# Two-layer conditioned trunk: gated convolution, then bidirectional state-space mixing

A Trainium2 kernel in Tile, and a series of changes to it. Each change is traced through the code, then its result is given.

The kernel carries a 1024-channel residual for 640 tokens as eight `[P, NT]` tiles `x[k]`, and its scale, shift and gain vectors come from the `ada` products. Layer 0 is a gated convolution block; layer 1 runs four groups `g` through `phase_x`, `phase_bc`, `phase_z` and `phase_b`, with `out2` adding the groups' outputs to the residual and a closing loop handling group 3. Weights are streamed by `split_w`, which loads `wf` and splits it into `wh` and `wl`, so that `dense_all` sums three float32r products in PSUM. ScalarE does the activations, VectorE and GpSimd the elementwise work, and TensorE the products, column sums and transposes. Tracked tile dependences order writers and readers, while tags with a fixed number of slots make a later tile wait until an earlier one is released.

## The inputs

The reference program's inputs, by name, type and shape:

~~~text
x_prompt: float32 [1, 128, 1024]
x_sample: float32 [1, 512, 1024]
state_fwd: float32 [1, 1, 32, 64, 128]
state_bwd: float32 [1, 1, 32, 64, 128]
c: float32 [1, 1024]
c_ctx: float32 [1024]
ada_w: float32 [2, 1024, 3072]
ada_b: float32 [2, 3072]
norm_g: float32 [2, 1024]
conv_w_in: float32 [1, 1024, 6144]
conv_b_in: float32 [1, 6144]
conv_w_dw: float32 [1, 31, 2048]
conv_b_dw: float32 [1, 2048]
conv_ln_g: float32 [1, 2048]
conv_ln_b: float32 [1, 2048]
conv_w_out: float32 [1, 2048, 1024]
ssd_w_in: float32 [1, 1024, 5184]
ssd_w_conv: float32 [1, 5, 3072]
ssd_b_conv: float32 [1, 3072]
ssd_dt_bias_f: float32 [1, 32]
ssd_dt_bias_b: float32 [1, 32]
ssd_a_log_f: float32 [1, 32]
ssd_a_log_b: float32 [1, 32]
ssd_d: float32 [1, 32]
ssd_norm_g: float32 [1, 2048]
ssd_w_out: float32 [1, 2048, 1024]
final_norm_g: float32 [1024]
~~~

## The kernel

This version passes the check below. Parts that the changes do not touch are left out, as marked.

~~~python
from contextlib import ExitStack
import concourse.bass as bass
import concourse.tile as tile
from concourse import mybir
from concourse._compat import with_exitstack
F32 = mybir.dt.float32
F32R = mybir.dt.float32r
I32 = mybir.dt.int32
AF = mybir.ActivationFunctionType
ALU = mybir.AluOpType
P = 128
NT = 640
NP = 128
HN = 320
KD = 8
EPS = 1e-6
CK = 31
NH = 32
NG = 4
PW = 642
_C = {}
_n = 0
for _name, _w in (
    ("ng0", 8), ("ng1", 8), ("fg", 8), ("ada_b", 48), ("cond", 16), ("w_c", 24 * 5), ("b_c", 24),
    ("sn_g", 16), ("dtb", 1), ("alog", 1), ("sel", 2), ("eye", 128), ("d", 32),
):
    _C[_name] = (_n, _n + _w)
    _n += _w
NCST = _n
# ... lines 30 to 34 left out
def trunk(ctx: ExitStack, tc: tile.TileContext, a: dict):
    nc = tc.nc
    PSUM = bass.MemoryType.PSUM
    gp = ctx.enter_context(tc.tile_pool(name="gp", bufs=1))
    dr = ctx.enter_context(tc.tile_pool(name="dr", bufs=1, space=bass.MemoryType.DRAM))
    V, S, G, T = nc.vector, nc.scalar, nc.gpsimd, nc.tensor
    cst = gp.tile([P, NCST], F32, name="cst")
    nc.sync.dma_start(out=cst, in_=a["cst"][:, 0:NCST])
    cst0 = []
    def c(name, i=0, n=1):
        o = _C[name][0] + i
        if o >= NCST:
            return cst0[0][:, o - NCST : o - NCST + n]
        return cst[:, o : o + n]
    eye = c("eye", 0, 128)
    ones = gp.tile([P, P], F32, name="ones")
    V.memset(ones, 1.0)
    junk = gp.tile([P, 1], F32, name="junk1")
    epsb = gp.tile([P, 1], F32, name="epsb")
    V.memset(epsb, EPS)
    x = []
    for k in range(KD):
        x.append(gp.tile([P, NT], F32, name=f"x{k}"))
    def split_w(src, n, sub, pool=gp, bufs=(2, 3, 3)):
        wf = pool.tile([P, 1024], F32, tag="wf", bufs=bufs[0], name="wf")
        nc.sync.dma_start(out=wf[:, :n], in_=src)
        wh = pool.tile([P, 1024], F32R, tag="wh", bufs=bufs[1], name="wh")
        S.copy(out=wh[:, :n], in_=wf[:, :n])
        wl = pool.tile([P, 1024], F32R, tag="wl", bufs=bufs[2], name="wl")
        sub.tensor_sub(out=wl[:, :n], in0=wf[:, :n], in1=wh[:, :n].bitcast(F32))
        return wh, wl
    ap_ctx = ctx.enter_context(ExitStack())
    ap = ap_ctx.enter_context(tc.tile_pool(name="ap", bufs=1))
    scz = ap.tile([P, KD, 32], F32, name="scz")
    V.memset(scz, 0.0)
    S.activation(out=scz[:, :, 0:2], in_=c("cond", 0, 16).rearrange("p (k c) -> p k c", c=2), func=AF.Silu)
    S.activation(out=junk, in_=scz[:, 0, 0:1], func=AF.Sqrt, scale=0.0, bias=epsb)
    mod = [gp.tile([P, 12, 2, 2], F32, name=f"mod{l}") for l in range(2)]
    def shift(l, k, cd):
        return mod[l][:, k, 0, cd : cd + 1]
    def gain(l, m, cd):
        return mod[l][:, 8 + m // 2, m % 2, cd : cd + 1]
    def ada_load(l, b, wtile, nk):
        ws = []
        for k0 in range(0, KD, nk):
            w = wtile("wa")
            nc.sync.dma_start(out=w[:, 0 : nk * 256], in_=a["w_ada"][12 * l + b, :, k0 * 256 : (k0 + nk) * 256])
            ws += [w[:, k * 256 : k * 256 + 256] for k in range(nk)]
        return l, b, ws
    def ada_products(ws, ps):
        for k, w in enumerate(ws):
            q = k % 4 * 32
            T.matmul(ps[q : q + 32, 0:256], lhsT=scz[:, k, :], rhs=w, start=k < 4, stop=k >= 4)
        row = ap.tile([P, 256], F32, tag="ada_row", bufs=2, name="ada_row")
        S.copy(out=row, in_=ps[:, 0:256])
        return row
    def ada_turn(row, ps):
        for j in range(2):
            T.matmul(ps[:, 2 * j : 2 * j + 2], lhsT=row[:, j * 128 : j * 128 + 128], rhs=c("sel", 0, 2), start=True, stop=True)
    def ada_bias(l, b, ps, act=False):
        if act:
            for j in range(2):
                S.activation(out=mod[l][:, b, j], in_=ps[:, 2 * j : 2 * j + 2], func=AF.Identity, bias=c("ada_b", 24 * l + 2 * b + j))
        else:
            V.tensor_tensor(out=mod[l][:, b], in0=ps.rearrange("p (j c) -> p j c", c=2), in1=c("ada_b", 24 * l + 2 * b, 2).unsqueeze(2).broadcast_to([P, 2, 2]), op=ALU.add)
    def ada_block(l, b, ws, ps):
        ada_turn(ada_products(ws, ps), ps[:, 256:260])
        ada_bias(l, b, ps[:, 256:260])
    gsc = [gp.tile([P, KD, 2], F32, name=f"gsc{l}") for l in range(2)]
    def ada_scale(l, k):
        S.activation(out=gsc[l][:, k, :], in_=mod[l][:, k, 1], func=AF.Identity, scale=c(f"ng{l}", k), bias=c(f"ng{l}", k))
    EVEN = ((0, HN, 0), (HN, NT, 0))
    ODD = ((0, 384, 0), (384, NT, 128))
    def dense(ps, wh, wl, wcol, hi, lo, first, last, banks=EVEN):
        ws, wls = wh[:, wcol : wcol + 128], wl[:, wcol : wcol + 128]
        for n, (w, h) in enumerate(((ws, hi), (wls, hi), (ws, lo))):
            for b, (t0, t1, at) in enumerate(banks):
                T.matmul(ps[:, b, at : at + t1 - t0], lhsT=w, rhs=h[:, t0:t1], start=first and n == 0, stop=last and n == 2)
    def dense_all(ps, wh, wl, tiles, wofs, banks=EVEN):
        nk = len(tiles)
        for b, (t0, t1, at) in enumerate(banks):
            for k, (hi, lo) in enumerate(tiles):
                ws, wls = wh[:, wofs[k] : wofs[k] + 128], wl[:, wofs[k] : wofs[k] + 128]
                for n, (w, t) in enumerate(((ws, hi), (ws, lo), (wls, hi))):
                    T.matmul(ps[:, b, at : at + t1 - t0], lhsT=w, rhs=t[:, t0:t1], start=k == 0 and n == 0, stop=k == nk - 1 and n == 2)
    SEGS = ((0, slice(0, 64)), (1, slice(64, HN)))
    def halves(t):
        return t.rearrange("p (b n) -> p b n", b=2)
    def gated_residual(l, m, ps):
        for cd, sl in SEGS:
            xv = halves(x[m])[:, :, sl]
            V.scalar_tensor_tensor(out=xv, in0=ps[:, :, sl], scalar=gain(l, m, cd), in1=xv, op0=ALU.mult, op1=ALU.add)
    FIVE = tuple((ch * 128, 128) for ch in range(5))
    def column_sums(ps, tiles, parts=FIVE):
        for i, (t0, nt) in enumerate(parts):
            for n, t in enumerate(tiles):
                last = T.matmul(ps[0:nt, i : i + 1], lhsT=t[:, t0 : t0 + nt], rhs=ones[:, 0:1], start=n == 0, stop=n == len(tiles) - 1)
        return last
    def spread(ps, col, parts=FIVE):
        for i, (t0, nt) in enumerate(parts):
            last = T.matmul(ps[:, t0 : t0 + nt], lhsT=col[0:nt, i : i + 1].broadcast_to([nt, P]), rhs=eye[0:nt, 0:nt], start=True, stop=True)
        return ps[:, 0 : parts[-1][0] + parts[-1][1]], last
    QN = 160
    def quarter_sums(ps, t, first, last):
        for q in range(4):
            T.matmul(ps[q * 32 : q * 32 + 32, :], lhsT=ones[:, 0:32], rhs=t[:, q * QN : q * QN + QN], start=first, stop=last)
    def quarter_rstd(ps, n, rqt):
        r = rqt("rq")
        S.activation(out=r, in_=ps, func=AF.Sqrt, scale=1.0 / n, bias=epsb)
        V.reciprocal(out=r, in_=r)
        return r
    def quarter_spread(ps, r):
        for q in range(4):
            T.matmul(ps[:, q // 2, q % 2 * QN : q % 2 * QN + QN], lhsT=eye[:, 32 * q : 32 * q + 1].broadcast_to([P, P]), rhs=r, start=True, stop=True)
        return ps[:, :, 0:HN]
    def hbuf(name, dt=F32R):
        return gp.tile([P, NT], dt, tag="hT", bufs=16, name=name)
    def modulate(l, k, t, o, sub=V, act=False):
        hi, lo = hbuf("h_hi"), hbuf("h_lo")
        for cd, sl in SEGS:
            tv = halves(t)[:, :, sl]
            ov, hv = (halves(z)[:, :, sl] if l == 0 else halves(z[:, 0:NP] if cd == 0 else z[:, NP:NT]) for z in (o, hi))
            sc, sh = gsc[l][:, k, cd : cd + 1], shift(l, k, cd)
            S.activation(out=hv, in_=tv, func=AF.Identity, scale=sc, bias=sh)
            if act:
                S.activation(out=ov, in_=tv, func=AF.Identity, scale=sc, bias=sh)
            else:
                V.tensor_scalar(out=ov, in0=tv, scalar1=sc, scalar2=sh, op0=ALU.mult, op1=ALU.add)
        sub.tensor_sub(out=lo, in0=o, in1=hi.bitcast(F32))
        return hi, lo
    def keep_order(begun):
        prev = {}
        for ins in nc.cur_bb.bb.instructions[begun:]:
            e = str(ins.engine)
            if e in prev:
                tc.add_manual_dep(ins, prev[e], mybir.DependencyInfo(mybir.DependencyClass.NoSync, mybir.DependencyReason.DATA), reason="order")
            prev[e] = ins.name
# ... lines 172 to 174 left out
    pp = ctx.enter_context(tc.tile_pool(name="l0ps", bufs=1, space=PSUM))
    def mm(name):
        return pp.tile([P, 2, 512], F32, tag="mm", bufs=2, name=name)
    tm_ctx = ctx.enter_context(ExitStack())
    tmp = tm_ctx.enter_context(tc.tile_pool(name="tm", bufs=1))
    cst0.append(tmp.tile([P, NCST0], F32, name="cst0"))
    px_ctx = ExitStack()
    px = px_ctx.enter_context(tc.tile_pool(name="xps", bufs=1, space=PSUM))
    with tc.tile_pool(name="sp", bufs=1) as sp, tc.tile_pool(name="sps", bufs=1, space=PSUM) as sps:
        def stt(name):
            return sp.tile([P, NT], F32, tag="st", bufs=11, name=name)
        def wat(name):
            return sp.tile([P, 1024], F32, tag="wa", bufs=12, name=name)
        def ada(k):
            ada_block(*ada_load(0, k, wat, 4), sps.tile([P, 512], F32, tag="ada", bufs=2, name="ada"))
            ada_scale(0, k)
        def product(k, xr):
            h.append(modulate(0, k, xr[k], stt("modo"), V, k % 2 == 1))
            for (g, ps), (wh, wl) in zip(first, wfirst):
                dense(ps, wh, wl, k * 128, *h[k], k == 0, k == 7)
        for k in range(KD):
            nc.sync.dma_start(out=x[k], in_=a["x"][:, k, :])
        rps = px.tile([P, 2, 512], F32, tag="x", bufs=1, name="rps")
        with tc.high_priority(offset=1000):
# ... lines 199 to 202 left out
            pr0 = quarter_spread(rps, quarter_rstd(rps[:, 0, 320:480], 1024, lambda name: sp.tile([P, QN], F32, name=name)))
# ... lines 204 to 210 left out
        first = [(16, mm("u16_")), (0, mm("u0_")), (17, px.tile([P, 2, 512], F32, tag="x", bufs=1, name="u17_"))]
# ... lines 212 to 219 left out
    with tc.tile_pool(name="l0", bufs=1) as lp:
        def cs(name, dt=F32):
            return lp.tile([P, NT], dt, tag="cs", bufs=32, name=name)
        ssum = lp.tile([P, 2, QN], F32, name="ssum")
        LAG = 10
        Z_AT = {5: (0,), 10: (1,), 13: (2,), 14: (3, 4), 15: (5, 6)}
        Z_END = list(range(7, 16))
# ... lines 227 to 230 left out
        def z_more(n):
            for _ in range(min(n, len(Z_END))):
                z_tile(Z_END.pop(0))
        ahead = []
        def in_tile(mt):
            while len(ahead) < 2 and order:
                m = order.pop(0)
                ahead.append((m, split_w(a["w_in1"][m], 1024, G)))
            m, (wh, wl) = ahead.pop(0)
            assert m == mt
            ps = mm(f"u{mt}_")
            dense_all(ps, wh, wl, h, [k * 128 for k in range(KD)])
            return ps
        cv = [None] * 16
        eb = []
        for i in range(3):
            t = lp.tile([P, 2, 30], F32, name=f"eb{i}")
            G.memset(t, 0.0)
            eb.append(t)
        def sigmoid(i, psg):
            sg = tmp.tile([P, NT], F32, tag="tm", bufs=2, name="sg")
            S.activation(out=halves(sg), in_=psg[:, :, 0:HN], func=AF.Sigmoid, bias=c("b_in", 16 + i))
            return sg
        def gate(i, sg, psa):
            v = tmp.tile([P, NT], F32, tag="v", bufs=4, name="v")
            V.scalar_tensor_tensor(out=halves(v), in0=psa[:, :, 0:HN], scalar=c("b_in", i), in1=halves(sg), op0=ALU.add, op1=ALU.mult)
            return i, v
        def w_dw(i, tap):
            return c("w_dw", i * CK + tap)
        def rows(t):
            return t.rearrange("p (r w) -> p r w", w=64)
        def conv(items, npool, final=False):
            order = sorted((t for t in range(CK) if t != 15), key=lambda t: -abs(t - 15))
            late, taps = order[:npool], order[npool:]
            accs = [cvp.tile([P, 1024], F32, tag="cva", bufs=2, name="cva")[:, 0:NT] for _ in items]
# ... lines 266 to 274 left out
            for (i, v), acc in zip(items, accs):
# ... lines 276 to 285 left out
                pr = lp.tile([P, 2, 15, 15], F32, tag="pr", bufs=1, name="seam")
# ... lines 287 to 292 left out
                for tap in late:
                    d = tap - 15
                    lo, hi = max(0, -d), min(64, 64 - d)
                    tp = lp.tile([P, 10, 52], F32, tag="tp", bufs=3, name="tp")
# ... lines 297 to 306 left out
        def ln_sums(i, ps):
            sq = tmp.tile([P, NT], F32, tag="tm", bufs=2, name="sq")
            S.activation(out=sq, in_=cv[i], func=AF.Square)
            for t, s in ((cv[i], 0), (sq, QN)):
                quarter_sums(ps[:, s : s + QN], t, True, True)
            if i:
                V.tensor_add(out=ssum, in0=ssum, in1=ps[:, 0 : 2 * QN].rearrange("p (a n) -> p a n", a=2))
            else:
                V.tensor_copy(out=ssum, in_=ps[:, 0 : 2 * QN].rearrange("p (a n) -> p a n", a=2))
        sz = [None] * 16
        def side(i):
            ps = mm("side")
            row = None
            if loaded:
                l, b, ws = loaded.pop(0)
                row = ada_products(ws, ps[:, 0, :])
            if i >= 0:
                ln_sums(i, ps[:, 1, :])
            if late:
                loaded.append(ada_load(*late.pop(0), cst_w, 2))
            return row and (l, b, row)
        def turned(sd, ps):
            if sd:
                l, b, row = sd
                ada_turn(row, ps[:, 0, HN : HN + 4])
                return lambda: ada_bias(l, b, ps[:, 0, HN : HN + 4])
            return lambda: None
        def gated(i):
            psg = in_tile(16 + i)
            sg = sigmoid(i, psg)
            sd = side(i - 6)
            psa = in_tile(i)
            bias = turned(sd, psa)
            item = gate(i, sg, psa)
            bias()
            return item
        def z_tile(j):
            ps = in_tile(32 + j)
            sz[j] = cs(f"sz{j}")
            S.activation(out=halves(sz[j]), in_=ps[:, :, 0:HN], func=AF.Silu, bias=c("b_in", 32 + j))
        def cst_w(name):
            return cs(name)
# ... lines 349 to 352 left out
        cvp = pa_ctx.enter_context(tc.tile_pool(name="cvps", bufs=1, space=PSUM))
# ... lines 354 to 371 left out
        def w_out1(depth):
            while len(wahead) < depth and worder:
                wahead.append(split_w(*worder.pop(0), G if len(worder) > 21 else V))
        def w_next():
            w_out1(2)
            return wahead.pop(0)
        z_more(1)
        pst = cvp.tile([P, 1024], F32, tag="cva", bufs=2, name="pst").rearrange("p (a n) -> p a n", a=2)
        for i in range(LAG, 16):
            sq = tmp.tile([P, NT], F32, tag="tm", bufs=2, name="sq")
# ... lines 382 to 387 left out
        mr = lp.tile([P, 2, QN], F32, name="mr")
        todo = []
        def then(ins):
            if todo:
                tc.add_manual_dep(ins.ins, todo[-1].ins.name, mybir.DependencyInfo(mybir.DependencyClass.NoSync, mybir.DependencyReason.DATA), reason="order")
            todo.append(ins)
        with tc.high_priority(offset=1000):
# ... lines 395 to 397 left out
            msq = lp.tile([P, QN], F32, name="msq")
# ... lines 399 to 403 left out
            mu = tmp.tile([P, NT], F32, tag="tm", bufs=2, name="mu")
            rl = tmp.tile([P, NT], F32, tag="tm", bufs=2, name="rl")
            pmr = [cvp.tile([P, 1024], F32, tag="cva", bufs=2, name="pmr").rearrange("p (b n) -> p b n", b=2) for _ in range(2)]
# ... lines 407 to 412 left out
        def normalise(i):
            t = cvp.tile([P, 1024], F32, tag="cva", bufs=2, name="cn")[:, 0:NT]
            then(V.tensor_sub(out=t, in0=cv[i], in1=mu))
            then(V.tensor_mul(out=t, in0=t, in1=rl))
            S.activation(out=t, in_=t, func=AF.Silu, scale=c("ln_g", i), bias=c("ln_b", i))
            scaled.append(t)
        def gate_z(i):
            then(V.tensor_mul(out=sz[i], in0=scaled[i], in1=sz[i]))
            hi = cs("y_hi", F32R) if i < 9 else hbuf("y_hi")
            S.copy(out=hi, in_=sz[i])
            lo = cs("y_lo", F32R)
            G.tensor_sub(out=lo, in0=sz[i], in1=hi.bitcast(F32))
            yh.append(hi)
            yl.append(lo)
# ... lines 427 to 436 left out
        def mo(name):
            return cvp.tile([P, 1024], F32, tag="cva", bufs=2, name=name).rearrange("p (b n) -> p b n", b=2)
# ... lines 439 to 441 left out
        for pi, (m0, nm) in enumerate(((0, 3), (3, 3), (6, 2))):
# ... lines 443 to 451 left out
            for j in range(nm):
# ... lines 453 to 458 left out
                elif m < 6:
                    V.tensor_add(out=acc, in0=acc, in1=sq)
                else:
                    sqs.append(sq)
        wfirst = [split_w(a["w_dt"], 1024, V), split_w(a["w_xbc"][0], 1024, V)]
        pgs = []
        def gates(n):
            for _ in range(n):
                if not pgs or len(pgs[-1][1]) == 2:
                    pgs.append((mo("ada"), []))
                l, b, ws = loaded.pop(0)
                pgs[-1][1].append((l, b, ada_products(ws, pgs[-1][0][:, len(pgs[-1][1]), :])))
        rps = mm("rps")
        gates(2)
        quarter_sums(rps[:, 0, HN : HN + QN], acc, True, False)
        for n, sq in enumerate(sqs):
            quarter_sums(rps[:, 0, HN : HN + QN], sq, False, n == 1)
        gates(2)
        rs1 = quarter_spread(rps, quarter_rstd(rps[:, 0, HN : HN + QN], 1024, lambda name: lp.tile([P, QN], F32, name=name)))
        for ps, blocks in pgs:
            for n, (l, b, row) in enumerate(blocks):
                ada_turn(row, ps[:, n, 256:260])
                ada_bias(l, b, ps[:, n, 256:260])
        first = [mm("dt"), mm("xs")]
        h = []
        xr = []
        for k in range(KD):
            xr.append(cs("xr"))
            V.tensor_mul(out=halves(xr[k]), in0=halves(x[k]), in1=rs1)
            h.append(modulate(1, k, xr[k], cs("modo"), V, k % 2 == 1))
            for ps, (wh, wl) in zip(first, wfirst):
                dense(ps, wh, wl, k * 128, *h[k], k == 0, k == 7, ODD)
    tm_ctx.close()
    ap_ctx.close()
    l1_ctx = ctx.enter_context(ExitStack())
    lp = l1_ctx.enter_context(tc.tile_pool(name="l1", bufs=1))
    if True:
        def t2k(name):
            return lp.tile([P, 656], F32, tag="xs", bufs=3, name=name)
        def tnt(name):
            return t2k(name)[:, 0:NT]
        def in_tile(name, src):
            ps = mm(name)
            wh, wl = split_w(src, 1024, V)
            dense_all(ps, wh, wl, h, [k * 128 for k in range(KD)], ODD)
            return ps
        up = []
        for i in range(2):
            t = lp.tile([P, 646], F32, name=f"up{i}")
            G.memset(t[:, 0:2], 0.0)
            G.memset(t[:, 130:132], 0.0)
            G.memset(t[:, 644:646], 0.0)
            up.append(t)
        nup = [0]
        def evacuate(ps):
            u = up[nup[0] % 2]
            nup[0] += 1
            S.copy(out=u[:, 2:130], in_=ps[:, 0, 0:NP])
            S.copy(out=halves(u[:, 132:644]), in_=ps[:, :, 128:384])
            return u
        msk = lp.tile([P, P], I32, name="msk")
        nc.sync.dma_start(out=msk, in_=a["msk"])
        colt = [lp.tile([P, 5, P], F32, name=f"cols{n}") for n in (1, 2)]
        cols1, cols2 = ([t[:, ch, :] for ch in range(5)] for t in colt)
        decb = lp.tile([P, P, 3], F32, name="decb")
        acd = dr.tile([P, 384], F32, name="acd")
        decd = dr.tile([P, 3], F32, name="decd")
        def at(back, ch, h):
            return 64 * back + 32 * (ch // 3) + h, ch % 3 * 128
        def tr(name):
            return lp.tile([P, NT], F32, tag="yhl", bufs=8, name=name)[:, 0:384]
        def chunks(t):
            return t.rearrange("p (c l) -> p c l", l=128)
        xr, rp, e, q, t, u, v, one = (tr(n) for n in ("xr", "rp", "e", "q", "t", "u", "v", "one"))
        G.memset(xr, 0.0)
        G.memset(one, 1.0)
        G.memset(chunks(one)[0:64, :, 0:1], 0.0)
        G.memset(chunks(one)[64:128, :, 127:128], 0.0)
        with tc.high_priority(offset=1000):
            an = lp.tile([P, 1], F32, name="an")
            S.activation(out=an, in_=c("alog"), func=AF.Exp)
            pdt = first[0]
            for r in (0, 64):
                S.activation(out=xr[r : r + 32, :], in_=pdt[r : r + 32, 0, 0:384], func=AF.Identity, bias=c("dtb")[r : r + 32, :])
                V.tensor_scalar(out=xr[r + 32 : r + 64, 0:256], in0=pdt[r + 32 : r + 64, 1, 128:384], scalar1=c("dtb")[r + 32 : r + 64, :], scalar2=None, op0=ALU.add)
        first[1] = evacuate(first[1])
        pa_ctx.close()
        pq = ctx.enter_context(tc.tile_pool(name="l1ps", bufs=1, space=PSUM))
        with tc.high_priority(offset=1000):
            V.scalar_tensor_tensor(out=e, in0=xr, scalar=-1.0, in1=xr, op0=ALU.mult, op1=ALU.min)
            S.activation(out=e, in_=e, func=AF.Exp)
            V.tensor_scalar(out=rp, in0=xr, scalar1=0.0, scalar2=None, op0=ALU.max)
            S.activation(out=v, in_=rp, func=AF.Exp, scale=-1.0)
            V.tensor_scalar(out=q, in0=e, scalar1=2.0, scalar2=None, op0=ALU.add)
            V.reciprocal(out=q, in_=q)
            V.tensor_mul(out=t, in0=e, in1=q)
            V.tensor_mul(out=t, in0=t, in1=t)
            V.tensor_scalar(out=u, in0=t, scalar1=1.0 / 17, scalar2=None, op0=ALU.mult)
            for n in (15, 13, 11, 9, 7, 5, 3):
                V.scalar_tensor_tensor(out=u, in0=u, scalar=1.0 / n, in1=t, op0=ALU.add, op1=ALU.mult)
            V.tensor_scalar(out=u, in0=u, scalar1=1.0, scalar2=2.0, op0=ALU.add, op1=ALU.mult)
            V.tensor_mul(out=q, in0=q, in1=u)
            V.tensor_mul(out=v, in0=v, in1=q)
# ... lines 562 to 564 left out
            V.tensor_add(out=e, in0=e, in1=rp)
            V.tensor_scalar(out=q, in0=e, scalar1=an, scalar2=-1.0, op0=ALU.mult, op1=ALU.mult)
            ac = rp
            V.tensor_tensor_scan(out=ac[0:64, :], data0=one[0:64, :], data1=q[0:64, :], initial=0.0, op0=ALU.mult, op1=ALU.add)
# ... lines 569 to 578 left out
            de = lp.tile([P, 3], F32, name="de")
# ... lines 580 to 583 left out
            for n, z in enumerate((v, ea, t, e)):
                pt = pq.tile([P, 512], F32, tag="b", bufs=3, name="pt")
# ... lines 586 to 591 left out
        def xbc(name, j, tag, bufs):
            u = evacuate(in_tile(name, a["w_xbc"][j])) if j else first.pop()
            acc = lp.tile([P, PW], F32, tag=tag, bufs=bufs, name=name)
            S.activation(out=acc, in_=u[:, 0:PW], func=AF.Identity, scale=c("w_c", j * 5), bias=c("b_c", j))
            for d in range(1, 5):
                V.scalar_tensor_tensor(out=acc, in0=u[:, d : d + PW], scalar=c("w_c", j * 5 + d), in1=acc, op0=ALU.mult, op1=ALU.add)
            silu[name] = S.activation(out=acc, in_=acc, func=AF.Silu)
            return acc
        silu = {}
        def cofs(ch):
            return 0 if ch == 0 else 2 + ch * 128
        D8 = lambda ap: ap.rearrange("p (h q) -> p h q", h=8)
        def bc64(cols, o):
            return cols[:, o : o + 8].unsqueeze(2).broadcast_to([P, 8, 64])
        grp = {}
        def to_tokens(src, dst):
            for c0, c1 in ((1, 5), (0, 1)):
                pt = pq.tile([P, 512], F32, tag="tr", bufs=1, name="ptx")
                for ch in range(c0, c1):
                    T.transpose(pt[:, (ch - c0) * 128 : (ch - c0) * 128 + 128], src[:, cofs(ch) : cofs(ch) + 128], eye)
                S.copy(out=dst[:, c0:c1, :], in_=pt[:, 0 : (c1 - c0) * 128].rearrange("p (c n) -> p c n", n=128))
        def phase_x(g):
            xt = lp.tile([P, 5, 512], F32, tag="xt", bufs=2, name="xt")
            grp[g] = dict(xt=[xt[:, ch, :] for ch in range(5)])
            for j in range(4):
                xs = xbc("xs", 4 * g + j, "xs", 3)
                to_tokens(xs, xt[:, :, j * 128 : j * 128 + 128])
                yield
        def phase_bc(g):
            B = xbc("B", 16 + g, "bc", 2)
            Bt = lp.tile([P, 5, 128], F32, tag="Bt", bufs=1, name="Bt")
            to_tokens(B, Bt)
            yield
            C = xbc("C", 20 + g, "bc", 2)
            grp[g].update(B=B, Bt=Bt, C=C, silu=silu["C"])
            yield
        last_spread, last_root = {}, {}
        def phase_z(g):
            zt = grp[g]["zt"] = lp.tile([P, 4, NT], F32, tag="zs", bufs=1, name="zs")
            for j in range(4):
                with ExitStack() as hold:
                    if g and j == 2:
                        hold.enter_context(tc.issue_after(last_spread[g - 1].ins))
                    ps = in_tile("pz", a["w_z"][4 * g + j])
                zh = halves(zt[:, j])
                S.activation(out=zh[:, :, 64:HN], in_=ps[:, :, 128:384], func=AF.Silu)
                S.activation(out=zh[:, :, 0:64], in_=ps[:, 0, 0:NP].rearrange("p (b n) -> p b n", b=2), func=AF.Silu)
                yield
        def phase_b(g):
# ... lines 641 to 643 left out
            for st, key, c0 in ((sf, "st_f", 1), (sb, "st_b", 4)):
                st[c0] = lp.tile([P, 512], F32, tag="st", bufs=6, name=f"{key}{c0}")
                nc.sync.dma_start(out=st[c0], in_=a[key][g])
            def chunk_state(ch, back):
                xw = lp.tile([P, 512], F32, tag="xw", bufs=2, name="xw")
                G.tensor_mul(out=D8(xw), in0=D8(xt[ch]), in1=bc64(cols2[ch], 32 * back + o8))
                ps = pq.tile([P, 512], F32, tag="b", bufs=3, name="pst")
                T.matmul(ps, lhsT=Bt[:, ch, :], rhs=xw, start=True, stop=True)
                return ps
            def chain(step, back):
                st = sb if back else sf
                ch = 4 - step if back else 1 + step
                nx = ch - 1 if back else ch + 1
                ps = chunk_state(ch, back)
                st[nx] = lp.tile([P, 512], F32, tag="st", bufs=6, name="stn")
                r, col = at(back, ch, o8)
                dec = decb[:, r : r + 8, col // 128].unsqueeze(2).broadcast_to([P, 8, 64])
                G.tensor_mul(out=D8(st[nx]), in0=D8(st[ch]), in1=dec)
                V.tensor_add(out=st[nx], in0=st[nx], in1=ps)
            def spare(name):
                return pq.tile([P, 512], F32, tag="b", bufs=3, name=name) if g < 3 else pq.tile([P, 512], F32, tag="tr", bufs=1, name=name)
            def final_prompt(back):
                ps = chunk_state(0, back)
                o = lp.tile([P, 512], F32, tag="st", bufs=6, name="stp")
                S.copy(out=o, in_=ps)
                nc.sync.dma_start(out=a["o_st"][back, g], in_=o)
            def decays(ch):
                gfs = []
                for hq in range(2):
                    gf = lp.tile([P, 512], F32, tag="gf", bufs=5, name="gf").rearrange("p (h n) -> p h n", h=4)
                    gb = lp.tile([P, 512], F32, tag="gf", bufs=5, name="gb").rearrange("p (h n) -> p h n", h=4)
                    for back, gt in enumerate((gf, gb)):
                        o = 32 * back + o8 + 4 * hq
                        r, col = at(back, ch, o8 + 4 * hq)
                        nc.sync.dma_start(out=gt, in_=acd[r : r + 4, col : col + 128].unsqueeze(0).broadcast_to([P, 4, 128]))
                        G.tensor_sub(out=gt, in0=gt, in1=cols1[ch][:, o : o + 4].unsqueeze(2).broadcast_to([P, 4, 128]))
                    V.copy_predicated(out=gf, mask=msk.unsqueeze(1).broadcast_to([P, 4, 128]), data=gb)
                    with ExitStack() as hold:
                        if True:
                            hold.enter_context(tc.issue_after(grp[g]["silu"].ins))
                            if g:
                                hold.enter_context(tc.issue_after(last_root[g - 1].ins))
                        S.activation(out=gf, in_=gf, func=AF.Exp)
                    gfs.append(gf)
                return gfs
            def chunk_y(ch, gfs):
                l0 = cofs(ch)
                pcb = pq.tile([P, 512], F32, tag="b", bufs=3, name="pcb")
                T.matmul(pcb[:, 0:128], lhsT=B[:, l0 : l0 + 128], rhs=C[:, l0 : l0 + 128], start=True, stop=True)
                cbd = lp.tile([P, 1], F32, tag="cbd", bufs=2, name="cbd")
                V.scalar_tensor_tensor(out=pcb[:, 128:256], in0=pcb[:, 0:128], scalar=1.0, in1=eye, op0=ALU.mult, op1=ALU.mult, accum_out=cbd)
                co = lp.tile([P, 8], F32, tag="co", bufs=2, name="co")
                V.scalar_tensor_tensor(out=co, in0=cols2[ch][:, 96 + o8 : 104 + o8], scalar=cbd, in1=c("d", o8, 8), op0=ALU.mult, op1=ALU.add)
                y = lp.tile([P, 512], F32, tag="y", bufs=2, name="y")
                G.tensor_mul(out=D8(y), in0=D8(xt[ch]), in1=co.unsqueeze(2).broadcast_to([P, 8, 64]))
                for gf in gfs:
                    V.tensor_mul(out=gf, in0=gf, in1=pcb[:, 0:128].unsqueeze(1).broadcast_to([P, 4, 128]))
                if ch:
                    for st, o in ((sf, 64 + o8), (sb, 96 + o8)):
                        po = pq.tile([P, 512], F32, tag="b", bufs=3, name="po")
                        T.matmul(po, lhsT=C[:, l0 : l0 + 128], rhs=st[ch], start=True, stop=True)
                        yo = lp.tile([P, 512], F32, tag="yo", bufs=2, name="yo")
                        V.tensor_mul(out=D8(yo), in0=D8(po), in1=bc64(cols1[ch], o))
                        G.tensor_add(out=y, in0=y, in1=yo)
                py = pq.tile([P, 512], F32, tag="b", bufs=3, name="py")
                for hh in range(8):
                    r, col = hh % 2 * 64, hh // 2 * 128
                    T.matmul(py[r : r + 64, col : col + 128], lhsT=xt[ch][:, hh * 64 : hh * 64 + 64], rhs=gfs[hh // 4][:, hh % 4, :], start=True, stop=True)
                yt = lp.tile([P, 512], F32, tag="yo", bufs=2, name="yt")
                S.copy(out=yt, in_=py)
# ... lines 714 to 718 left out
                if ch:
                    t0 = (0, 64, 192, 384, 512)[ch]
                    zv, yv = zt[:, :, t0 : t0 + 128], yt.rearrange("p (j n) -> p j n", j=4)
                else:
                    zv, yv = zt.rearrange("p j (b n) -> p j b n", b=2)[:, :, :, 0:64], yt.rearrange("p (j b n) -> p j b n", j=4, b=2)
                V.tensor_mul(out=zv, in0=zv, in1=yv)
# ... lines 725 to 732 left out
            grp[g].update(yh=yh, yl=yl)
            for j in range(4):
                for lst in (yh, yl):
                    lst.append(lp.tile([P, NT], F32R, tag="yhl", bufs=8, name="yhl") if g < 3 else hbuf("yhl"))
            def normalised(sides):
                ps = {b: spare("rms") for b in sides}
                sums = ps[sides[0]][:, HN : HN + QN]
                rows, tok = slice(64 * sides[0], 64 * sides[-1] + 64), slice(HN * sides[0], HN * sides[-1] + HN)
                for j in range(4):
                    sqs = []
                    for b in sides:
                        sqs.append(lp.tile([P, 512], F32, tag=("xw", "yo")[b], bufs=2, name="ysq"))
                        S.activation(out=sqs[-1][:, 0:HN], in_=zt[:, j, b * HN : b * HN + HN], func=AF.Square)
                    for b, sq in zip(sides, sqs):
                        for q in (0, 1):
                            r = 64 * b + 32 * q
                            T.matmul(sums[r : r + 32, :], lhsT=ones[:, 0:32], rhs=sq[:, q * QN : q * QN + QN], start=j == 0, stop=j == 3)
                r = lp.tile([P, QN], F32, tag="rq", bufs=1, name="rq")[rows]
                last_root[g] = S.activation(out=r, in_=sums[rows], func=AF.Sqrt, scale=1.0 / 512, bias=epsb[rows])
                V.reciprocal(out=r, in_=r)
                for b in sides:
                    for q in (2 * b, 2 * b + 1):
                        last_spread[g] = T.matmul(ps[b][:, q % 2 * QN : q % 2 * QN + QN], lhsT=eye[rows, 32 * q : 32 * q + 1].broadcast_to([rows.stop - rows.start, P]), rhs=r, start=True, stop=True)
                for j in range(4):
                    t = zt[:, j]
                    for b in sides:
                        sl = slice(b * HN, b * HN + HN)
                        V.scalar_tensor_tensor(out=t[:, sl], in0=t[:, sl], scalar=c("sn_g", 4 * g + j), in1=ps[b][:, 0:HN], op0=ALU.mult, op1=ALU.mult)
                    S.copy(out=yh[j][:, tok], in_=t[:, tok])
                    V.tensor_sub(out=yl[j][:, tok], in0=t[:, tok], in1=yh[j][:, tok].bitcast(F32))
                    yield
            order = (4, 3, 2, 1, 0) if g < 3 else (4, 3, 0, 2, 1)
            gfs = decays(order[0])
            for n, ch in enumerate(order):
                if n < 3:
                    chain(n, 1)
                ready = gfs
                if PRE and n < 4:
                    gfs = decays(order[n + 1])
                chunk_y(ch, ready)
                if not PRE and n < 4:
                    gfs = decays(order[n + 1])
                yield
                if g == 3 and n == 2:
                    yield from normalised((1,))
            yield from normalised((0, 1) if g < 3 else (0,))
        def out2(g):
            yh, yl = grp[g]["yh"], grp[g]["yl"]
            for mp in range(4):
                wh, wl = split_w(a["w_out2"][g, mp], 1024, G)
                for j in range(2):
                    ps = mm("o2")
                    dense_all(ps, wh, wl, list(zip(yh, yl)), [k * 256 + j * 128 for k in range(4)])
                    gated_residual(1, 2 * mp + j, ps)
                yield
        AHEAD = 1000
        PRE = True
        def rest(*gens):
            for g in gens:
                for _ in g:
                    pass
        rest(phase_x(0))
        for g in range(NG):
            rest(phase_bc(g))
            rest(phase_z(g))
            if g:
                rest(out2(g - 1))
            with tc.high_priority(offset=AHEAD):
                rest(phase_b(g))
            if g < 3:
                rest(phase_x(g + 1))
        yh, yl = grp[3]["yh"], grp[3]["yl"]
        w = {}
        for mp in range(4):
            if mp < 3:
                wh, wl = split_w(a["w_out2"][3, mp], 1024, V)
                for k in range(4):
                    w[k, mp] = wh[:, k * 256 : k * 256 + 256], wl[:, k * 256 : k * 256 + 256]
                continue
            wf = gp.tile([P, 1024], F32, tag="wf", bufs=2, name="wf")
            nc.sync.dma_start(out=wf, in_=a["w_out2"][3, mp])
            for kp in range(2):
                wh, wl = hbuf("wh3")[:, 0:512], hbuf("wl3")[:, 0:512]
                S.copy(out=wh, in_=wf[:, kp * 512 : kp * 512 + 512])
                V.tensor_sub(out=wl, in0=wf[:, kp * 512 : kp * 512 + 512], in1=wh.bitcast(F32))
                for k in range(2):
                    w[2 * kp + k, mp] = wh[:, k * 256 : k * 256 + 256], wl[:, k * 256 : k * 256 + 256]
        parts = ((0, 128), (128, 128), (256, 64))
        for b in (1, 0):
            tok = slice(b * HN, b * HN + HN)
            acc = lp.tile([P, HN], F32, tag="xs", bufs=3, name="acc")
            for m in range(KD):
                ps = mm("o2")[:, 0, 0:HN]
                for k in range(4):
                    wh, wl = (z[:, m % 2 * 128 : m % 2 * 128 + 128] for z in w[k, m // 2])
                    for n, (wt, t) in enumerate(((wh, yh[k]), (wh, yl[k]), (wl, yh[k]))):
                        T.matmul(ps, lhsT=wt, rhs=t[:, tok], start=k == 0 and n == 0, stop=k == 3 and n == 2)
                for cd, sl in SEGS:
                    xv = x[m][:, tok][:, sl]
                    V.scalar_tensor_tensor(out=xv, in0=ps[:, sl], scalar=gain(1, m, cd), in1=xv, op0=ALU.mult, op1=ALU.add)
                if m == 0:
                    S.activation(out=acc, in_=x[m][:, tok], func=AF.Square)
                else:
                    sq = lp.tile([P, HN], F32, tag="xs", bufs=3, name="sq")
# ... lines 837 to 839 left out
            ps = pq.tile([P, 512], F32, tag="b", bufs=3, name="rps")
            column_sums(ps[:, 384:387], [acc, sq], parts)
            rc = gp.tile([P, 5], F32, tag="rc", bufs=1, name="rc")
# ... lines 843 to 846 left out
            for k in range(KD):
                o = lp.tile([P, 512], F32, tag="st", bufs=6, name="fo")[:, 0:HN]
# ... lines 849 to 867 left out
    def rows4(v):
        return np.concatenate([v[0:32], v[0:32], v[32:64], v[32:64]])
# ... lines 870 to 875 left out
    def put(name, arr):
        lo, hi = _C[name]
        cs[: arr.shape[0], lo:hi] = arr
    def cols(v):
        return v.reshape(-1, P).T
# ... lines 881 to 904 left out
OUTS = {"o_y": (P, KD, NT), "o_st": (2, NG, P, 512)}
def unlayout(o_y, o_st):
    import numpy as np
    y = np.ascontiguousarray(o_y.transpose(2, 1, 0)).reshape(2, HN, 1024)
    st = np.ascontiguousarray(o_st.reshape(2, NG, P, 8, 64).transpose(0, 1, 3, 4, 2)).reshape(2, 1, 1, NH, 64, 128)
    return (
        np.ascontiguousarray(y[:, :64]).reshape(1, NP, 1024),
        np.ascontiguousarray(y[:, 64:]).reshape(1, NT - NP, 1024),
        st[0],
        st[1],
    )
def kernel(**inputs):
# ... lines 917 to 921 left out
    for n, v in arrays.items():
        aps[n] = nc.dram_tensor(n, v.shape, mybir.dt.from_np(v.dtype), kind="ExternalInput").ap()
    for n, s in OUTS.items():
        aps[n] = nc.dram_tensor(n, s, F32, kind="ExternalOutput").ap()
# ... lines 926 to 930 left out
~~~

## The check

Each version is built for the chip and then run in the instruction-level simulator with its race detector on. The run must end, and the outputs must be finite and agree with the reference within bounds. A version can fail by a data race (a PSUM bank conflict among them), a semaphore race, a deadlock, NaN or inf, wrong values, a read of memory that it has not written, or a refusal by the build. The simulator fills memory that was never written with NaN and refuses most reads of bytes that still belong to an earlier tile. Tile gives a tile its slot at its first write; tiles of one tag take their slots in the order in which the code first writes them, while other ready work may be reordered; a deadlock over slots is found when the kernel is built.

## Change 1, to the kernel above

~~~diff
--- before.py
+++ after.py
@@ -13,6 +13,7 @@
 NP = 128
 HN = 320
 KD = 8
+WB, GF = (2, 2, 3), 7
 EPS = 1e-6
 CK = 31
 NH = 32
@@ -55,7 +56,10 @@
     x = []
     for k in range(KD):
         x.append(gp.tile([P, NT], F32, name=f"x{k}"))
-    def split_w(src, n, sub, pool=gp, bufs=(2, 3, 3)):
+    wp_ctx = ctx.enter_context(ExitStack())
+    wp = [wp_ctx.enter_context(tc.tile_pool(name="wp", bufs=1)), (2, 3, 3)]
+    def split_w(src, n, sub, pool=None, bufs=None):
+        pool, bufs = pool or wp[0], bufs or wp[1]
         wf = pool.tile([P, 1024], F32, tag="wf", bufs=bufs[0], name="wf")
         nc.sync.dma_start(out=wf[:, :n], in_=src)
         wh = pool.tile([P, 1024], F32R, tag="wh", bufs=bufs[1], name="wh")
@@ -490,8 +494,10 @@
                 dense(ps, wh, wl, k * 128, *h[k], k == 0, k == 7, ODD)
     tm_ctx.close()
     ap_ctx.close()
+    wp_ctx.close()
     l1_ctx = ctx.enter_context(ExitStack())
     lp = l1_ctx.enter_context(tc.tile_pool(name="l1", bufs=1))
+    wp[:] = lp, WB
     if True:
         def t2k(name):
             return lp.tile([P, 656], F32, tag="xs", bufs=3, name=name)
@@ -625,7 +631,7 @@
             C = xbc("C", 20 + g, "bc", 2)
             grp[g].update(B=B, Bt=Bt, C=C, silu=silu["C"])
             yield
-        last_spread, last_root = {}, {}
+        last_spread = {}
         def phase_z(g):
             zt = grp[g]["zt"] = lp.tile([P, 4, NT], F32, tag="zs", bufs=1, name="zs")
             for j in range(4):
@@ -670,8 +676,8 @@
             def decays(ch):
                 gfs = []
                 for hq in range(2):
-                    gf = lp.tile([P, 512], F32, tag="gf", bufs=5, name="gf").rearrange("p (h n) -> p h n", h=4)
-                    gb = lp.tile([P, 512], F32, tag="gf", bufs=5, name="gb").rearrange("p (h n) -> p h n", h=4)
+                    gf = lp.tile([P, 512], F32, tag="gf", bufs=GF, name="gf").rearrange("p (h n) -> p h n", h=4)
+                    gb = lp.tile([P, 512], F32, tag="gf", bufs=GF, name="gb").rearrange("p (h n) -> p h n", h=4)
                     for back, gt in enumerate((gf, gb)):
                         o = 32 * back + o8 + 4 * hq
                         r, col = at(back, ch, o8 + 4 * hq)
@@ -681,8 +687,6 @@
                     with ExitStack() as hold:
                         if True:
                             hold.enter_context(tc.issue_after(grp[g]["silu"].ins))
-                            if g:
-                                hold.enter_context(tc.issue_after(last_root[g - 1].ins))
                         S.activation(out=gf, in_=gf, func=AF.Exp)
                     gfs.append(gf)
                 return gfs
@@ -690,14 +694,14 @@
                 l0 = cofs(ch)
                 pcb = pq.tile([P, 512], F32, tag="b", bufs=3, name="pcb")
                 T.matmul(pcb[:, 0:128], lhsT=B[:, l0 : l0 + 128], rhs=C[:, l0 : l0 + 128], start=True, stop=True)
+                for gf in gfs:
+                    V.tensor_mul(out=gf, in0=gf, in1=pcb[:, 0:128].unsqueeze(1).broadcast_to([P, 4, 128]))
                 cbd = lp.tile([P, 1], F32, tag="cbd", bufs=2, name="cbd")
                 V.scalar_tensor_tensor(out=pcb[:, 128:256], in0=pcb[:, 0:128], scalar=1.0, in1=eye, op0=ALU.mult, op1=ALU.mult, accum_out=cbd)
                 co = lp.tile([P, 8], F32, tag="co", bufs=2, name="co")
                 V.scalar_tensor_tensor(out=co, in0=cols2[ch][:, 96 + o8 : 104 + o8], scalar=cbd, in1=c("d", o8, 8), op0=ALU.mult, op1=ALU.add)
                 y = lp.tile([P, 512], F32, tag="y", bufs=2, name="y")
                 G.tensor_mul(out=D8(y), in0=D8(xt[ch]), in1=co.unsqueeze(2).broadcast_to([P, 8, 64]))
-                for gf in gfs:
-                    V.tensor_mul(out=gf, in0=gf, in1=pcb[:, 0:128].unsqueeze(1).broadcast_to([P, 4, 128]))
                 if ch:
                     for st, o in ((sf, 64 + o8), (sb, 96 + o8)):
                         po = pq.tile([P, 512], F32, tag="b", bufs=3, name="po")
@@ -741,14 +745,14 @@
                 for j in range(4):
                     sqs = []
                     for b in sides:
-                        sqs.append(lp.tile([P, 512], F32, tag=("xw", "yo")[b], bufs=2, name="ysq"))
+                        sqs.append(lp.tile([P, 512], F32, tag="xw", bufs=2, name="ysq"))
                         S.activation(out=sqs[-1][:, 0:HN], in_=zt[:, j, b * HN : b * HN + HN], func=AF.Square)
                     for b, sq in zip(sides, sqs):
                         for q in (0, 1):
                             r = 64 * b + 32 * q
                             T.matmul(sums[r : r + 32, :], lhsT=ones[:, 0:32], rhs=sq[:, q * QN : q * QN + QN], start=j == 0, stop=j == 3)
                 r = lp.tile([P, QN], F32, tag="rq", bufs=1, name="rq")[rows]
-                last_root[g] = S.activation(out=r, in_=sums[rows], func=AF.Sqrt, scale=1.0 / 512, bias=epsb[rows])
+                S.activation(out=r, in_=sums[rows], func=AF.Sqrt, scale=1.0 / 512, bias=epsb[rows])
                 V.reciprocal(out=r, in_=r)
                 for b in sides:
                     for q in (2 * b, 2 * b + 1):
@@ -809,7 +813,7 @@
                 for k in range(4):
                     w[k, mp] = wh[:, k * 256 : k * 256 + 256], wl[:, k * 256 : k * 256 + 256]
                 continue
-            wf = gp.tile([P, 1024], F32, tag="wf", bufs=2, name="wf")
+            wf = lp.tile([P, 1024], F32, tag="wf", bufs=wp[1][0], name="wf")
             nc.sync.dma_start(out=wf, in_=a["w_out2"][3, mp])
             for kp in range(2):
                 wh, wl = hbuf("wh3")[:, 0:512], hbuf("wl3")[:, 0:512]
~~~

The change moves `split_w`'s tiles to a pool `wp`, closed before layer 1 and replaced there by `lp` with counts `WB`, raises `gf` to `GF` slots, drops the `last_root` hold, and puts both squares in tag `xw`. Two things are to be checked: whether tag `wh` has a slot for every tile the closing loop still reads, and whether no `wp` tile is needed after `wp_ctx.close()`.

After `wp[:] = lp, WB`, tag `wh` in `lp` has two slots. With `if mp < 3:` the last part calls `split_w` for `mp` 0, 1 and 2, and `w[k, mp]` keeps all three `wh` tiles. `for b in (1, 0):` walks `m` from 0 to 7 twice and reads `w[k, m // 2]`, so block 0 is read again at `b` = 0, `m` 0 and 1, and block 1 at `b` = 0, `m` 2 and 3.

The third tile's first write, `S.copy(out=wh[:, :n], in_=wf[:, :n])`, therefore needs matmuls of the `b` = 0 pass to finish. Their accumulators come from `mm("o2")`, whose tag is first written in code order, behind the accumulator of `b` = 1, `m` = 4. That accumulator's first matmul reads `w[0, 2]`, the third `wh` tile itself. The circle is closed: three live tiles on two slots.

At the other place, the `wfirst` pairs in `wp` are read by `dense(...)` above `tm_ctx.close()`, and layer 1's `in_tile` allocates from `lp`. The close is harmless; the slot count stops the build.

Verdict: it deadlocks.

Result: the version deadlocked.

~~~text
DeadlockException: Deadlock detected!
Tile wh_10878 (needed by I-10879, InstTensorCopy from kernel.py::66) is waiting for a slot of tag 'wh' (without tag= or offset=, a tile's tag is its name) of pool 'l1' (bufs=2); all of that tag's slots are held by wh_10866, wh_10872.
If the tiles on a line above must be live at the same time, raise bufs= for their tag or give some of them another tag.
  line 930, in kernel: with tile.TileContext(nc, schedule_with_timeline_sim=True) as tc:
~~~

## Change 2, to the kernel above

~~~diff
--- before.py
+++ after.py
@@ -534,13 +534,12 @@
         G.memset(one, 1.0)
         G.memset(chunks(one)[0:64, :, 0:1], 0.0)
         G.memset(chunks(one)[64:128, :, 127:128], 0.0)
-        with tc.high_priority(offset=1000):
-            an = lp.tile([P, 1], F32, name="an")
-            S.activation(out=an, in_=c("alog"), func=AF.Exp)
-            pdt = first[0]
-            for r in (0, 64):
-                S.activation(out=xr[r : r + 32, :], in_=pdt[r : r + 32, 0, 0:384], func=AF.Identity, bias=c("dtb")[r : r + 32, :])
-                V.tensor_scalar(out=xr[r + 32 : r + 64, 0:256], in0=pdt[r + 32 : r + 64, 1, 128:384], scalar1=c("dtb")[r + 32 : r + 64, :], scalar2=None, op0=ALU.add)
+        an = lp.tile([P, 1], F32, name="an")
+        S.activation(out=an, in_=c("alog"), func=AF.Exp)
+        pdt = first[0]
+        for r in (0, 64):
+            S.activation(out=xr[r : r + 32, :], in_=pdt[r : r + 32, 0, 0:384], func=AF.Identity, bias=c("dtb")[r : r + 32, :])
+            V.tensor_scalar(out=xr[r + 32 : r + 64, 0:256], in0=pdt[r + 32 : r + 64, 1, 128:384], scalar1=c("dtb")[r + 32 : r + 64, :], scalar2=None, op0=ALU.add)
         first[1] = evacuate(first[1])
         pa_ctx.close()
         pq = ctx.enter_context(tc.tile_pool(name="l1ps", bufs=1, space=PSUM))
@@ -625,7 +624,7 @@
             C = xbc("C", 20 + g, "bc", 2)
             grp[g].update(B=B, Bt=Bt, C=C, silu=silu["C"])
             yield
-        last_spread, last_root = {}, {}
+        last_spread = {}
         def phase_z(g):
             zt = grp[g]["zt"] = lp.tile([P, 4, NT], F32, tag="zs", bufs=1, name="zs")
             for j in range(4):
@@ -681,8 +680,6 @@
                     with ExitStack() as hold:
                         if True:
                             hold.enter_context(tc.issue_after(grp[g]["silu"].ins))
-                            if g:
-                                hold.enter_context(tc.issue_after(last_root[g - 1].ins))
                         S.activation(out=gf, in_=gf, func=AF.Exp)
                     gfs.append(gf)
                 return gfs
@@ -690,14 +687,14 @@
                 l0 = cofs(ch)
                 pcb = pq.tile([P, 512], F32, tag="b", bufs=3, name="pcb")
                 T.matmul(pcb[:, 0:128], lhsT=B[:, l0 : l0 + 128], rhs=C[:, l0 : l0 + 128], start=True, stop=True)
+                for gf in gfs:
+                    V.tensor_mul(out=gf, in0=gf, in1=pcb[:, 0:128].unsqueeze(1).broadcast_to([P, 4, 128]))
                 cbd = lp.tile([P, 1], F32, tag="cbd", bufs=2, name="cbd")
                 V.scalar_tensor_tensor(out=pcb[:, 128:256], in0=pcb[:, 0:128], scalar=1.0, in1=eye, op0=ALU.mult, op1=ALU.mult, accum_out=cbd)
                 co = lp.tile([P, 8], F32, tag="co", bufs=2, name="co")
                 V.scalar_tensor_tensor(out=co, in0=cols2[ch][:, 96 + o8 : 104 + o8], scalar=cbd, in1=c("d", o8, 8), op0=ALU.mult, op1=ALU.add)
                 y = lp.tile([P, 512], F32, tag="y", bufs=2, name="y")
                 G.tensor_mul(out=D8(y), in0=D8(xt[ch]), in1=co.unsqueeze(2).broadcast_to([P, 8, 64]))
-                for gf in gfs:
-                    V.tensor_mul(out=gf, in0=gf, in1=pcb[:, 0:128].unsqueeze(1).broadcast_to([P, 4, 128]))
                 if ch:
                     for st, o in ((sf, 64 + o8), (sb, 96 + o8)):
                         po = pq.tile([P, 512], F32, tag="b", bufs=3, name="po")
@@ -741,14 +738,14 @@
                 for j in range(4):
                     sqs = []
                     for b in sides:
-                        sqs.append(lp.tile([P, 512], F32, tag=("xw", "yo")[b], bufs=2, name="ysq"))
+                        sqs.append(lp.tile([P, 512], F32, tag="xw", bufs=2, name="ysq"))
                         S.activation(out=sqs[-1][:, 0:HN], in_=zt[:, j, b * HN : b * HN + HN], func=AF.Square)
                     for b, sq in zip(sides, sqs):
                         for q in (0, 1):
                             r = 64 * b + 32 * q
                             T.matmul(sums[r : r + 32, :], lhsT=ones[:, 0:32], rhs=sq[:, q * QN : q * QN + QN], start=j == 0, stop=j == 3)
                 r = lp.tile([P, QN], F32, tag="rq", bufs=1, name="rq")[rows]
-                last_root[g] = S.activation(out=r, in_=sums[rows], func=AF.Sqrt, scale=1.0 / 512, bias=epsb[rows])
+                S.activation(out=r, in_=sums[rows], func=AF.Sqrt, scale=1.0 / 512, bias=epsb[rows])
                 V.reciprocal(out=r, in_=r)
                 for b in sides:
                     for q in (2 * b, 2 * b + 1):
~~~

The change takes the `an` and `xr` setup out of high priority, drops the `last_root` hold on the `Exp`, moves the `gf` products ahead of `cbd`, and puts both sides' squares in tag `xw`. Two things are to be checked: whether two `xw` slots serve `chunk_state` and both squares in `normalised`, and whether tracked dependences alone order the writes of `xr` and `an` before their readers.

Tag `xw` has two slots. `chunk_state` writes one tile by `G.tensor_mul` and its one reader is the matmul into `pst`. In `normalised`, each `j` writes at most two squares, one per side, and the matmuls into `sums`, two per square, are their only readers. Those matmuls do not read the squares of the next `j`, so both slots come back before the next pair is written. The PSUM tiles concerned, `pst` and then `rms`, also follow the code's order, so no earlier `xw` tile waits for a later one.

`xr` is cleared by `G.memset(xr, 0.0)`, then written in row blocks by `S.activation` and `V.tensor_scalar`, and read by the instructions that make `e` and `rp`. `an` is written by the `Exp` and read as `scalar1=an` for `q`. These are recorded write-after-write and read-after-write dependences, and the semaphore waits that they need are generated from them. Priority only chooses among instructions whose dependences are met, so a reader at offset 1000 still follows its writers. `pdt` gives up its `mm` slot after these reads, which need nothing from later `mm` tiles.

Verdict: it passes the check.

Result: the version passed the check.

## Change 3, to the kernel above

~~~diff
--- before.py
+++ after.py
@@ -54,7 +54,7 @@
     V.memset(epsb, EPS)
     x = []
     for k in range(KD):
-        x.append(gp.tile([P, NT], F32, name=f"x{k}"))
+        x.append(gp.tile([P, NT], F32, tag="xT", bufs=8, name=f"x{k}"))
     def split_w(src, n, sub, pool=gp, bufs=(2, 3, 3)):
         wf = pool.tile([P, 1024], F32, tag="wf", bufs=bufs[0], name="wf")
         nc.sync.dma_start(out=wf[:, :n], in_=src)
@@ -120,9 +120,9 @@
     SEGS = ((0, slice(0, 64)), (1, slice(64, HN)))
     def halves(t):
         return t.rearrange("p (b n) -> p b n", b=2)
-    def gated_residual(l, m, ps):
+    def gated_residual(l, m, ps, xm=None):
         for cd, sl in SEGS:
-            xv = halves(x[m])[:, :, sl]
+            xv = halves(x[m] if xm is None else xm)[:, :, sl]
             V.scalar_tensor_tensor(out=xv, in0=ps[:, :, sl], scalar=gain(l, m, cd), in1=xv, op0=ALU.mult, op1=ALU.add)
     FIVE = tuple((ch * 128, 128) for ch in range(5))
     def column_sums(ps, tiles, parts=FIVE):
@@ -479,12 +479,14 @@
             for n, (l, b, row) in enumerate(blocks):
                 ada_turn(row, ps[:, n, 256:260])
                 ada_bias(l, b, ps[:, n, 256:260])
+        xd = [dr.tile([P, NT], F32, name=f"xd{k}") for k in range(KD)]
         first = [mm("dt"), mm("xs")]
         h = []
         xr = []
         for k in range(KD):
             xr.append(cs("xr"))
             V.tensor_mul(out=halves(xr[k]), in0=halves(x[k]), in1=rs1)
+            nc.sync.dma_start(out=xd[k], in_=x[k])
             h.append(modulate(1, k, xr[k], cs("modo"), V, k % 2 == 1))
             for ps, (wh, wl) in zip(first, wfirst):
                 dense(ps, wh, wl, k * 128, *h[k], k == 0, k == 7, ODD)
@@ -526,7 +528,7 @@
         def at(back, ch, h):
             return 64 * back + 32 * (ch // 3) + h, ch % 3 * 128
         def tr(name):
-            return lp.tile([P, NT], F32, tag="yhl", bufs=8, name=name)[:, 0:384]
+            return gp.tile([P, NT], F32, tag="xT", bufs=8, name=name)[:, 0:384]
         def chunks(t):
             return t.rearrange("p (c l) -> p c l", l=128)
         xr, rp, e, q, t, u, v, one = (tr(n) for n in ("xr", "rp", "e", "q", "t", "u", "v", "one"))
@@ -670,8 +672,8 @@
             def decays(ch):
                 gfs = []
                 for hq in range(2):
-                    gf = lp.tile([P, 512], F32, tag="gf", bufs=5, name="gf").rearrange("p (h n) -> p h n", h=4)
-                    gb = lp.tile([P, 512], F32, tag="gf", bufs=5, name="gb").rearrange("p (h n) -> p h n", h=4)
+                    gf = lp.tile([P, 512], F32, tag="gf", bufs=6, name="gf").rearrange("p (h n) -> p h n", h=4)
+                    gb = lp.tile([P, 512], F32, tag="gb", bufs=5, name="gb").rearrange("p (h n) -> p h n", h=4)
                     for back, gt in enumerate((gf, gb)):
                         o = 32 * back + o8 + 4 * hq
                         r, col = at(back, ch, o8 + 4 * hq)
@@ -733,7 +735,7 @@
             grp[g].update(yh=yh, yl=yl)
             for j in range(4):
                 for lst in (yh, yl):
-                    lst.append(lp.tile([P, NT], F32R, tag="yhl", bufs=8, name="yhl") if g < 3 else hbuf("yhl"))
+                    lst.append(gp.tile([P, NT], F32R, tag="xT", bufs=8, name="yhl") if g < 3 else hbuf("yhl"))
             def normalised(sides):
                 ps = {b: spare("rms") for b in sides}
                 sums = ps[sides[0]][:, HN : HN + QN]
@@ -778,6 +780,13 @@
             yield from normalised((0, 1) if g < 3 else (0,))
         def out2(g):
             yh, yl = grp[g]["yh"], grp[g]["yl"]
+            res = []
+            def load():
+                if len(res) < KD:
+                    res.append(lp.tile([P, NT], F32, tag="res", bufs=3, name="res"))
+                    nc.sync.dma_start(out=res[-1], in_=xd[len(res) - 1])
+            load()
+            load()
             for mp in range(4):
                 wh, wl = split_w(a["w_out2"][g, mp], 1024, G)
                 for j in range(2):
~~~

The change puts the `x` tiles, `tr` tiles and early `yhl` tiles in one eight-slot tag `xT`, copies `x` to DRAM tiles `xd`, gives `gb` its own tag, and loads two `res` tiles in `out2`. Two things are to be checked: whether every use of `x[m]` precedes the reuse of its `xT` slot, and whether `gated_residual` in `out2` works on a tile that still holds the residual.

Tag `xT` of `gp` has eight slots, and `x[0]` to `x[7]` fill all of them. `tr` asks the same tag for eight more; the first to be written is `xr`, by `G.memset(xr, 0.0)`. A slot is released only after every access to its tile. The list `x` is never rebound, and the closing loop still updates `x[m][:, tok]` for all eight `m`, far below that memset.

In `out2` the call is `gated_residual(1, 2 * mp + j, ps)`. It passes no `xm`, so `x[m] if xm is None else xm` selects `x[m]`. The residual is there, but each call is one more late access to an `x` tile, while the two `res` tiles are loaded and never read.

The circle closes as follows. `xr` waits for an `x` slot. The `x` tiles wait for `out2` and the closing loop. `out2` multiplies `yh` and `yl`, which for `g` < 3 are `xT` tiles first written after `xr`. None of them can get a slot before `xr` does, so nothing releases any of the eight.

Verdict: it deadlocks.

Result: the version deadlocked.

~~~text
DeadlockException: Deadlock detected!
Tile xr_5935 (needed by I-5943, InstMemset from kernel.py::535) is waiting for a slot of tag 'xT' of pool 'gp' (bufs=8); all of that tag's slots are held by x0_67, x1_68, x2_69, x3_70, x4_71, x5_72, x6_73, x7_74.
Tile B_7360 (needed by I-7361, InstActivation from kernel.py::597) is waiting for a slot of tag 'bc' of pool 'l1' (bufs=2); all of that tag's slots are held by B_6315, C_6389.
Tile pz_7499 (needed by I-7506, InstMatmult from kernel.py::119) is waiting for a slot of tag 'mm' of pool 'l0ps' (bufs=2); all of that tag's slots are held by dt_5728, pz_7442.
Tile zs_7441 (needed by I-7497, InstActivation from kernel.py::639) is waiting for a slot of tag 'zs' (without tag= or offset=, a tile's tag is its name) of pool 'l1' (bufs=1); all of that tag's slots are held by zs_6396.
[cut]
~~~

## Change 4, to the kernel above

~~~diff
--- before.py
+++ after.py
@@ -54,7 +54,7 @@
     V.memset(epsb, EPS)
     x = []
     for k in range(KD):
-        x.append(gp.tile([P, NT], F32, name=f"x{k}"))
+        x.append(gp.tile([P, NT], F32, tag="xT", bufs=8, name=f"x{k}"))
     def split_w(src, n, sub, pool=gp, bufs=(2, 3, 3)):
         wf = pool.tile([P, 1024], F32, tag="wf", bufs=bufs[0], name="wf")
         nc.sync.dma_start(out=wf[:, :n], in_=src)
@@ -120,9 +120,9 @@
     SEGS = ((0, slice(0, 64)), (1, slice(64, HN)))
     def halves(t):
         return t.rearrange("p (b n) -> p b n", b=2)
-    def gated_residual(l, m, ps):
+    def gated_residual(l, m, ps, xm=None):
         for cd, sl in SEGS:
-            xv = halves(x[m])[:, :, sl]
+            xv = halves(x[m] if xm is None else xm)[:, :, sl]
             V.scalar_tensor_tensor(out=xv, in0=ps[:, :, sl], scalar=gain(l, m, cd), in1=xv, op0=ALU.mult, op1=ALU.add)
     FIVE = tuple((ch * 128, 128) for ch in range(5))
     def column_sums(ps, tiles, parts=FIVE):
@@ -479,12 +479,14 @@
             for n, (l, b, row) in enumerate(blocks):
                 ada_turn(row, ps[:, n, 256:260])
                 ada_bias(l, b, ps[:, n, 256:260])
+        xd = [dr.tile([P, NT], F32, name=f"xd{k}") for k in range(KD)]
         first = [mm("dt"), mm("xs")]
         h = []
         xr = []
         for k in range(KD):
             xr.append(cs("xr"))
             V.tensor_mul(out=halves(xr[k]), in0=halves(x[k]), in1=rs1)
+            nc.sync.dma_start(out=xd[k], in_=x[k])
             h.append(modulate(1, k, xr[k], cs("modo"), V, k % 2 == 1))
             for ps, (wh, wl) in zip(first, wfirst):
                 dense(ps, wh, wl, k * 128, *h[k], k == 0, k == 7, ODD)
@@ -526,7 +528,7 @@
         def at(back, ch, h):
             return 64 * back + 32 * (ch // 3) + h, ch % 3 * 128
         def tr(name):
-            return lp.tile([P, NT], F32, tag="yhl", bufs=8, name=name)[:, 0:384]
+            return gp.tile([P, NT], F32, tag="xT", bufs=8, name=name)[:, 0:384]
         def chunks(t):
             return t.rearrange("p (c l) -> p c l", l=128)
         xr, rp, e, q, t, u, v, one = (tr(n) for n in ("xr", "rp", "e", "q", "t", "u", "v", "one"))
@@ -670,8 +672,8 @@
             def decays(ch):
                 gfs = []
                 for hq in range(2):
-                    gf = lp.tile([P, 512], F32, tag="gf", bufs=5, name="gf").rearrange("p (h n) -> p h n", h=4)
-                    gb = lp.tile([P, 512], F32, tag="gf", bufs=5, name="gb").rearrange("p (h n) -> p h n", h=4)
+                    gf = lp.tile([P, 512], F32, tag="gf", bufs=6, name="gf").rearrange("p (h n) -> p h n", h=4)
+                    gb = lp.tile([P, 512], F32, tag="gb", bufs=5, name="gb").rearrange("p (h n) -> p h n", h=4)
                     for back, gt in enumerate((gf, gb)):
                         o = 32 * back + o8 + 4 * hq
                         r, col = at(back, ch, o8 + 4 * hq)
@@ -733,7 +735,7 @@
             grp[g].update(yh=yh, yl=yl)
             for j in range(4):
                 for lst in (yh, yl):
-                    lst.append(lp.tile([P, NT], F32R, tag="yhl", bufs=8, name="yhl") if g < 3 else hbuf("yhl"))
+                    lst.append(gp.tile([P, NT], F32R, tag="xT", bufs=8, name="yhl") if g < 3 else hbuf("yhl"))
             def normalised(sides):
                 ps = {b: spare("rms") for b in sides}
                 sums = ps[sides[0]][:, HN : HN + QN]
@@ -778,12 +780,22 @@
             yield from normalised((0, 1) if g < 3 else (0,))
         def out2(g):
             yh, yl = grp[g]["yh"], grp[g]["yl"]
+            res = []
+            def load():
+                if len(res) < KD:
+                    res.append(lp.tile([P, NT], F32, tag="res", bufs=3, name="res"))
+                    nc.sync.dma_start(out=res[-1], in_=xd[len(res) - 1])
+            load()
+            load()
             for mp in range(4):
                 wh, wl = split_w(a["w_out2"][g, mp], 1024, G)
                 for j in range(2):
+                    m = 2 * mp + j
                     ps = mm("o2")
                     dense_all(ps, wh, wl, list(zip(yh, yl)), [k * 256 + j * 128 for k in range(4)])
-                    gated_residual(1, 2 * mp + j, ps)
+                    gated_residual(1, m, ps, res[m])
+                    nc.sync.dma_start(out=xd[m], in_=res[m])
+                    load()
                 yield
         AHEAD = 1000
         PRE = True
@@ -802,6 +814,9 @@
             if g < 3:
                 rest(phase_x(g + 1))
         yh, yl = grp[3]["yh"], grp[3]["yl"]
+        for k in range(KD):
+            x[k] = gp.tile([P, NT], F32, tag="xT", bufs=8, name=f"xf{k}")
+            nc.sync.dma_start(out=x[k], in_=xd[k])
         w = {}
         for mp in range(4):
             if mp < 3:
~~~

The change keeps layer 1's residual in DRAM tiles `xd`, updated through `res` in `out2` and reloaded before the closing loop, while `x`, `tr` and early `yhl` tiles share tag `xT`. Two things are to be checked: whether every `xT` tile's last reader can run before its slot's next first write, and whether each load from `xd` follows the latest store to that tile.

Tag `xT` serves sets of eight tiles in code order: `x`, the `tr` tiles, the `yhl` tiles of groups 0, 1 and 2, then `xf`. The first `x` tiles are last read by the `xr[k]` product and the store to `xd[k]`, both before `tr`. The printed uses of the `tr` tiles end above `rest(phase_x(0))`, before any `yhl` tile. Afterwards `gated_residual(1, m, ps, res[m])` works on `res`, and the closing loop finds the rebound `x[k]`. Group `g - 1`'s `yhl` tiles are read by `out2(g - 1)`, which stands before `phase_b(g)` writes the next eight. `out2(2)` precedes `xf`, and group 3 uses `hbuf`. No reader waits for a later set.

Each `xd[m]` is a tracked tile with four stores, one from `x` and three from `out2`, and four loads alternating with them. The DMA page of the Trainium skill says that a shared queue does not order a read after an earlier DMA's write; the tracked dependence supplies the completion wait. After `m`'s store, `load()` fetches block `m + 2`, so `res[m]` always exists. Three `res` slots hold `m`, `m + 1` and `m + 2`, and the oldest is released by its own store.

Verdict: it passes the check.

Result: the version passed the check.
